# A change to a kernel

A Trainium2 kernel in Tile. Each change is traced through the code before it is run; then its result is given, and at the end why.

## The inputs

From the reference program:

~~~python
D_MODEL = 1024
BATCH = 1
SEQ = 1024
DEPTH = 1
GRID_W = 64
CTX_LEN = 256
D_MIX = D_MODEL
D_CONV = D_MIX // 2
CONV_HEADS = 8
CONV_HEAD_DIM = D_CONV // CONV_HEADS
D_CONV_H = (CONV_HEADS // 2) * CONV_HEAD_DIM
D_SSM = D_MIX - D_CONV
SSM_GROUP = 16
SSM_GROUPS = D_SSM // SSM_GROUP
SSM_STATE = 64
D_IN = 3 * D_CONV + D_SSM
D_FF = 2816
N_MOD = 9
EPS = 1e-6
DT_MIN = 1e-3
DT_MAX = 1e-1
kernel_name = "hymba_style_conv_s5_macaron_dit_block"
_drawn_inputs = setup_inputs
def setup_inputs(seed: int = 0) -> dict:
    key = jax.random.key(seed)
    ks = iter(jax.random.split(key, 40))
    f32 = jnp.float32
    def nrm(shape, scale):
        return scale * jax.random.normal(next(ks), shape, f32)
    def gain(shape):
        return 1.0 + nrm(shape, 0.05)
    L = DEPTH
    G, P, H = SSM_GROUPS, SSM_STATE, SSM_GROUP
    return {
        'x': nrm((BATCH, SEQ, D_MODEL), 1.0),
        'c': nrm((BATCH, D_MODEL), 1.0),
        'ctx': nrm((BATCH, CTX_LEN, D_MODEL), 1.0),
        'c_ctx': nrm((D_MODEL,), 1.0),
        'w_ada': nrm((L, D_MODEL, N_MOD * D_MODEL), 0.5 * D_MODEL ** -0.5),
        'b_ada': nrm((L, N_MOD * D_MODEL), 0.02),
        'ffn1_g_pre': gain((L, D_MODEL)),
        'ffn1_g_post': gain((L, D_MODEL)),
        'ffn1_w_gu': nrm((L, D_MODEL, 2 * D_FF), D_MODEL ** -0.5),
        'ffn1_w_down': nrm((L, D_FF, D_MODEL), D_FF ** -0.5),
        'mix_g_pre': gain((L, D_MODEL)),
        'mix_g_post': gain((L, D_MODEL)),
        'w_in': nrm((L, D_MODEL, D_IN), D_MODEL ** -0.5),
        'conv_w': nrm((L, 3, D_CONV), 3 ** -0.5),
        'ssm_lam_re': -0.5 + nrm((L, 2, G, P), 0.01),
        'ssm_lam_im': math.pi * jnp.arange(P, dtype=f32) + nrm((L, 2, G, P), 0.01),
        'ssm_log_dt': jax.random.uniform(next(ks), (L, 2, G), f32, math.log(DT_MIN), math.log(DT_MAX)),
        'ssm_b_re': nrm((L, 2, G, P, H), H ** -0.5),
        'ssm_b_im': nrm((L, 2, G, P, H), H ** -0.5),
        'ssm_c_re': nrm((L, 2, G, H, P), 0.5),
        'ssm_c_im': nrm((L, 2, G, H, P), 0.5),
        'ssm_d': nrm((L, D_SSM), 0.5),
        'w_glu': nrm((L, D_SSM, D_SSM), D_SSM ** -0.5),
        'b_glu': nrm((L, D_SSM), 0.02),
        'w_out': nrm((L, D_MIX, D_MODEL), D_MIX ** -0.5),
        'ffn2_g_pre': gain((L, D_MODEL)),
        'ffn2_g_post': gain((L, D_MODEL)),
        'ffn2_w_gu': nrm((L, D_MODEL, 2 * D_FF), D_MODEL ** -0.5),
        'ffn2_w_down': nrm((L, D_FF, D_MODEL), D_FF ** -0.5),
    }
def setup_inputs(seed=0):
    import zlib
    import numpy as np
    out = dict(_drawn_inputs(seed))
    spreads = {}
    factors = {'ctx': 173.64,
     'c_ctx': 41.032,
     'ffn1_g_pre': 4.784,
     'ffn1_g_post': 6.721,
     'mix_g_post': 3.53,
     'ssm_lam_re': 200.0,
     'b_glu': 55.137,
     'ffn2_g_pre': 5.712,
     'ffn2_g_post': 7.574,
     'w_glu': 2.683,
     'ssm_lam_im': 3.648,
     'ssm_log_dt': 4.189,
     'ssm_b_re': 4.015,
     'ssm_b_im': 3.853,
     'ssm_c_re': 4.018,
     'ssm_c_im': 4.025}
    for name, (base, spread) in spreads.items():
        noise = np.random.default_rng([zlib.crc32(name.encode()), seed]).standard_normal(out[name].shape)
        drawn = base * np.exp(spread * noise) if base else spread * noise
        out[name] = jnp.asarray(drawn.astype(out[name].dtype))
    for name, factor in factors.items():
        out[name] = (out[name] * factor).astype(out[name].dtype)
    return out
~~~

## The kernel

This version passes the check below. Parts that the changes do not touch are left out, as marked.

~~~python
import math
from contextlib import ExitStack
import concourse.bass as bass
import concourse.tile as tile
from concourse import mybir
from concourse.masks import make_identity
F32 = mybir.dt.float32
F32R = mybir.dt.float32r
I32 = mybir.dt.int32
AF = mybir.ActivationFunctionType
OP = mybir.AluOpType
AX = mybir.AxisListType
P = 128
D = 1024
KT = D // P
DFF = 2816
NF = DFF // P
NT = 1024
NC = 256
EPS = 1e-6
G = 32
PAIRS = G // 2
H = 16
T8 = 8
CL = NT // T8
CC = NC // T8
CS = CC + CL
PI = math.pi
BO, CO, EO, TO = 0, 512, 1024, 1664
PW = 1920
class Kernel:
    def __init__(self, tc, es, ins, out):
        self.tc = tc
        self.nc = tc.nc
        self.es = es
        self.i = ins
        self.out = out
        self.n = 0
        self.fill = None
    def nm(self, base):
        self.n += 1
        return f"{base}_{self.n}"
    def pool(self, name, bufs=1, **kw):
        return self.es.enter_context(self.tc.tile_pool(name=name, bufs=bufs, **kw))
    def t(self, pool, shape, tag, dt=F32, bufs=None):
        kw = {} if bufs is None else {"bufs": bufs}
        return pool.tile(shape, dt, tag=tag, name=self.nm(tag), **kw)
    def ps(self):
        return self.psum.tile([P, 512], F32, tag="ps", name=self.nm("ps"))
    def step(self, n=1):
        for _ in range(n):
            if self.fill is not None:
                try:
                    next(self.fill)
                except StopIteration:
                    self.fill = None
    def drain(self):
        while self.fill is not None:
            self.step()
    def load(self, dst, src):
        self.nc.sync.dma_start(dst, src)
    def tr(self, dst, src, n):
        self.nc.tensor.matmul(dst, src, self.ident[:n, :n], start=True, stop=True)
    def split(self, hi, lo, src):
        self.nc.scalar.activation(hi, src, AF.Copy)
        self.nc.vector.tensor_tensor(lo, src, hi.bitcast(F32), OP.subtract)
    def mul(self, o, a, b, e=None):
        (e or self.nc.vector).tensor_tensor(o, a, b, OP.mult)
    def add(self, o, a, b, e=None):
        (e or self.nc.vector).tensor_tensor(o, a, b, OP.add)
    def sub(self, o, a, b, e=None):
        (e or self.nc.vector).tensor_tensor(o, a, b, OP.subtract)
    def ts(self, o, a, s1, s2=None, op0=OP.mult, op1=OP.add):
        if s2 is None:
            self.nc.vector.tensor_scalar(o, a, s1, None, op0=op0)
        else:
            self.nc.vector.tensor_scalar(o, a, s1, s2, op0=op0, op1=op1)
    def stt(self, o, a, s, b, op0, op1):
        self.nc.vector.scalar_tensor_tensor(o, a, s, b, op0=op0, op1=op1)
    def setup(self):
# ... lines 81 to 83 left out
        self.psum = self.pool("psum", bufs=8, space=bass.MemoryType.PSUM)
        self.sm = self.pool("sm", bufs=8)
        self.wp = self.pool("wp", bufs=2)
        self.tp = self.pool("tp", bufs=6)
        self.hp = self.pool("hp", bufs=16)
        dr = self.dr
        self.x1d = self.t(dr, [T8, CL, D], "x1d")
# ... lines 91 to 95 left out
        self.ud = self.t(dr, [G * H, T8, CL], "ud")
# ... lines 97 to 106 left out
        pt = self.ps()
# ... lines 108 to 121 left out
        pt = self.ps()
# ... lines 123 to 142 left out
        self.modc = {}
    def ada_load(self, mod, kt, pool, tag):
        w = self.t(pool, [P, D], tag)
        self.load(w, self.i["w_ada"][0, kt * P : (kt + 1) * P, mod * D : (mod + 1) * D])
        return w
    def ada_acc(self, acc, w, kt, cond):
        s = self.scol[:, 8 * cond + kt : 8 * cond + kt + 1]
        if kt == 0:
            self.ts(acc, w, s)
        else:
            self.stt(acc, w, s, acc, OP.mult, OP.add)
    def ada_col(self, acc, mod, cond):
        nc = self.nc
        tmp = self.t(self.tp, [P, D], "t")
        nc.vector.transpose(tmp, acc)
        red = self.t(self.sm, [P, 32], "sm")
        nc.vector.tensor_reduce(
            red, tmp.rearrange("p (b j) -> p b j", j=32), axis=AX.X, op=OP.add
        )
        pt = self.ps()
        nc.tensor.matmul(pt[:, :32], self.sel, red, start=True, stop=True)
        col = self.t(self.cp, [P, KT], f"mod{mod}_{cond}")
        for q in range(4):
            r = slice(32 * q, 32 * q + 32)
            self.add(
                col[r, :],
                pt[r, :32].rearrange("p (k q) -> p q k", q=4)[:, q, :],
                self.b_ada(mod)[r, :],
            )
        self.modc[mod, cond] = col
        return col
    def ada_scale(self, mod, cond, k):
        col = self.modc[mod, cond]
        self.stt(col, col, 1.0, self.gpre(k), OP.add, OP.mult)
    def ada_gate(self, mod, cond, k, half, slot):
        col = self.modc[mod, cond]
        self.stt(col, col, 0.5 if half else 1.0, self.gpost(k), OP.mult, OP.mult)
        pt = self.ps()
        self.tr(pt[:KT, :P], col, P)
        row = self.t(self.tp, [KT, P], "t")
        self.nc.vector.tensor_copy(row, pt[:KT, :P])
        self.load(self.rowd[slot][:, :], row)
    def gate_tile(self, slot):
        g = self.t(self.tp, [P, D], "gate", bufs=1)
        self.load(
            g, self.rowd[slot].rearrange("k p -> (k p)").partition_broadcast(P)
        )
        return g
    def ada_mod(self, mod, conds):
        accs = [self.t(self.tp, [P, D], "t") for _ in conds]
        for kt in range(KT):
            w = self.ada_load(mod, kt, self.tp, "t")
            for a, cond in zip(accs, conds):
                self.ada_acc(a, w, kt, cond)
            yield
        for a, cond in zip(accs, conds):
            self.ada_col(a, mod, cond)
        yield
    def rsq(self, ss):
        v = self.t(self.sm, [P, 1], "sv")
        self.ts(v, ss, 1.0 / D, EPS)
        y = self.t(self.sm, [P, 1], "sy")
        yi = self.t(self.sm, [P, 1], "sy", dt=I32)
        self.nc.vector.tensor_scalar(
            yi, v.bitcast(I32), 1, None, op0=OP.logical_shift_right
        )
        self.nc.vector.tensor_scalar(
            y.bitcast(I32), yi, -1.0, 1597463007.0, op0=OP.mult, op1=OP.add
        )
        for _ in range(3):
            q = self.t(self.sm, [P, 1], "sq")
            self.stt(q, y, y, v, OP.mult, OP.mult)
            self.ts(q, q, -0.5, 1.5)
            z = self.t(self.sm, [P, 1], "sy")
            self.mul(z, y, q)
            y = z
        return y
    def sumsq(self, src):
        ss = self.t(self.sm, [P, 1], "ss")
        junk = self.t(self.tp, [P, D], "t2", dt=mybir.dt.bfloat16, bufs=3)
        self.nc.scalar.activation(junk, src, AF.Square, accum_out=ss)
        return ss
    def prenorm(self, xs, a, b, hi, lo):
        nc = self.nc
        n = len(xs)
        dg = self.t(self.tp, [P, n, P], "t2", bufs=3)
        for k, xt in enumerate(xs):
            r = self.rsq(self.sumsq(xt))
            self.ts(dg[:, k, :], self.ident, r)
        for kt in range(KT):
            pt = self.ps()
            for k, xt in enumerate(xs):
                nc.tensor.matmul(
                    pt[:, k * P : (k + 1) * P],
                    xt[:, kt * P : (kt + 1) * P],
                    dg[:, k, :],
                    start=True,
                    stop=True,
                )
            h = self.t(self.tp, [P, 512], "t2", bufs=3)
            h = h[:, : n * P]
            nc.scalar.activation(
                h, pt[:, : n * P], AF.Identity, scale=a[:, kt : kt + 1], bias=b[:, kt : kt + 1]
            )
            nc.vector.tensor_copy(hi(kt), h)
            self.sub(lo(kt), h, hi(kt).bitcast(F32))
    def postnorm(self, y, gate, xsrc):
        r = self.rsq(self.sumsq(y))
        xr = self.t(self.tp, [P, D], "t")
        self.load_block(xr, xsrc)
        self.stt(y, y, r, gate, OP.mult, OP.mult)
        self.add(y, y, xr)
    def load_block(self, dst, src):
        if isinstance(src, list):
            for k, s in enumerate(src):
                self.load(dst[32 * k : 32 * k + 32, :], s)
        else:
            self.load(dst, src)
    def wcols(self, w, c0, alt=None):
        raw = self.t(self.wp, [P, KT, P], "wr", bufs=4)
        self.load(raw, w[:, c0 : c0 + P].rearrange("(k p) n -> p k n", p=P))
        if alt is None:
            hi = self.t(self.wp, [P, KT, P], "wh", dt=F32R)
            lo = self.t(self.wp, [P, KT, P], "wl", dt=F32R)
        else:
            hi = self.t(alt[0], [P, KT, P], alt[1], dt=F32R)
            lo = self.t(alt[0], [P, KT, P], alt[1], dt=F32R)
        self.split(hi, lo, raw)
        return hi, lo
    def wrows(self, w, r0, alt=None):
        raw = self.t(self.wp, [P, D], "wr", bufs=4)
        self.load(raw, w[r0 : r0 + P, :])
        if alt is None:
            hi = self.t(self.wp, [P, D], "wh", dt=F32R)
            lo = self.t(self.wp, [P, D], "wl", dt=F32R)
        else:
            hi = self.t(alt[0], [P, D], alt[1], dt=F32R)
            lo = self.t(alt[0], [P, D], alt[1], dt=F32R)
        self.split(hi, lo, raw)
        return hi, lo
    def proj(self, pt, w, hi, lo, nk=KT):
        nc = self.nc
        for kt in range(nk):
            wh, wl = w[0][:, kt, :], w[1][:, kt, :]
            nc.tensor.matmul(pt, wh, hi(kt), start=kt == 0, stop=False)
            nc.tensor.matmul(pt, wh, lo(kt), start=False, stop=False)
            nc.tensor.matmul(pt, wl, hi(kt), start=False, stop=kt == nk - 1)
    def ffn_g(self, wgu, hi, lo, ntok, sget, fills, alt=None):
        nc = self.nc
        n = min(512, ntok)
        nh = ntok // n
        todo = []
        f = 0
        if alt is not None and nh == 2:
            todo = [(0, 0), (1, 0), (0, 1), (1, 1)]
            f = 2
        todo += [(g, h) for g in range(f, NF) for h in range(nh)]
        ws = {}
        for f, h in todo:
            if f not in ws:
                self.step(fills)
                ws[f] = [
                    self.wcols(wgu, f * P + q * DFF, alt if f == 1 else None) for q in range(2)
                ]
            cs = slice(h * n, (h + 1) * n)
            pg, pu = self.ps(), self.ps()
            self.proj(pg[:, :n], ws[f][0], lambda k: hi(k)[:, cs], lambda k: lo(k)[:, cs])
            self.proj(pu[:, :n], ws[f][1], lambda k: hi(k)[:, cs], lambda k: lo(k)[:, cs])
            sg = self.t(self.tp, [P, 512], "t2", bufs=3)
            nc.scalar.activation(sg[:, :n], pg[:, :n], AF.Silu)
            self.mul(sget(f)[:, cs], sg[:, :n], pu[:, :n])
    def ffn_d(self, wd, sget, t0, ntb, sspool, epilogue, fills=0):
        nc = self.nc
        n = ntb * P
        acc = [[self.ps() for _ in range(2)] for _ in range(ntb)]
        def mm(tb, k, w, ss):
            sh = ss[:, 0, tb * P : (tb + 1) * P]
            sl = ss[:, 1, tb * P : (tb + 1) * P]
            for l, r, st, sp in ((sh, w[0], True, False), (sh, w[1], False, False), (sl, w[0], False, True)):
                for q in range(2):
                    nc.tensor.matmul(
                        acc[tb][q],
                        l,
                        r[:, q * 512 : (q + 1) * 512],
                        start=st and k == 0,
                        stop=sp and k == NF - 1,
                    )
        last = []
        for k in range(NF):
            self.step(fills)
            w = self.wrows(wd, k * P)
            pool, tag = sspool(k)
            ss = self.t(pool, [P, 2, n], tag, dt=F32R)
            self.split(ss[:, 0, :], ss[:, 1, :], sget(k)[:, t0 * P : t0 * P + n])
            if k < NF - 2:
                for tb in range(ntb):
                    mm(tb, k, w, ss)
            else:
                last.append((k, w, ss))
        ys = []
        for tb in range(ntb):
            for k, w, ss in last:
                mm(tb, k, w, ss)
        for tb in range(ntb):
            y = self.t(self.tp, [P, D], "t")
            nc.scalar.activation(y[:, :512], acc[tb][0], AF.Copy)
            nc.vector.tensor_copy(y[:, 512:], acc[tb][1])
            ys.append(y)
            epilogue(t0 + tb, y)
        return ys
# ... lines 353 to 388 left out
    def cmul(self, orr, oi, ar, ai, br, bi, t1, e=None):
        self.mul(orr, ar, br, e)
        self.mul(t1, ai, bi, e)
        self.sub(orr, orr, t1, e)
        self.mul(oi, ar, bi, e)
        self.mul(t1, ai, br, e)
        self.add(oi, oi, t1, e)
    def s5_prep(self, pool, tag):
        nc, i = self.nc, self.i
        pl = nc.gpsimd
        slot = lambda shape: self.t(pool, shape, tag)
        arena = slot([P, D])
        used = [0]
        def A(n):
            v = arena[:, used[0] : used[0] + n]
            used[0] += n
            assert used[0] <= D
            return v
# ... lines 407 to 415 left out
        pt = self.ps()
# ... lines 417 to 444 left out
        for lo, n, m in ((2, 1, 1), (3, 2, 2), (5, 4, 4)):
# ... lines 446 to 514 left out
        ct = slot([P, 2, 32, H])
# ... lines 516 to 588 left out
        self.add(lag0, lag0, kt_[0:16, 1].rearrange("p a n -> p (a n)"))
        for t in range(T8):
            r = slice(t * H, t * H + H)
            if t < 7:
                self.load(self.gd[:, :, 14 - t], kt_[r, 0].rearrange("p a (q k) -> p (a q) k", q=2))
            if t > 0:
                self.load(self.gd[:, :, 7 - t], kt_[r, 1].rearrange("p a (q k) -> p (a q) k", q=2))
        self.load(self.gd[:, :, 7], lag0.rearrange("p (g k) -> p g k", k=H))
        yield
        for t in range(T8):
            r = slice(t * H, t * H + H)
            self.load(self.td[r], self.gd[:, :, 7 - t : 15 - t].rearrange("h g l k -> h g (l k)"))
        yield
        for d in range(2):
            for o in range(2):
                dps = slice(16 * d + 8 * o, 16 * d + 8 * o + 8)
                mr, mi, xt = slot([P, 8, T8, H]), slot([P, 8, T8, H]), slot([P, 8, T8, H])
                if d == 0:
                    pr, pi = pw[:, 0, 1:9, dps], pw[:, 1, 1:9, dps]
                else:
                    pr, pi = pw[:, 0, 8:0:-1, dps], pw[:, 1, 8:0:-1, dps]
                shp = [P, 8, T8, H]
                prb = pr.rearrange("p t a -> p a t").unsqueeze(3).to_broadcast(shp)
                pib = pi.rearrange("p t a -> p a t").unsqueeze(3).to_broadcast(shp)
                cr_ = ct[:, 0, dps, :].unsqueeze(2).to_broadcast(shp)
                ci_ = ct[:, 1, dps, :].unsqueeze(2).to_broadcast(shp)
                self.mul(mr, cr_, prb, pl)
                self.mul(xt, ci_, pib, pl)
                self.add(mr, mr, xt, pl)
                yield
                self.mul(mi, ci_, prb, pl)
                self.mul(xt, cr_, pib, pl)
                self.sub(mi, mi, xt, pl)
                for r, m in ((0, mr), (1, mi)):
                    c0 = CO + 256 * d + 128 * r
                    self.load(pdv[:, 8 * o : 8 * o + 8, c0 : c0 + P], m.rearrange("p a t h -> p a (t h)"))
                yield
        for r in range(2):
            for d in range(2):
                c0 = EO + 320 * d + 160 * r
                self.load(pdv[:, :, c0 : c0 + 32], e32[r][:, 16 * d : 16 * d + 16, :])
        for b in range(8):
            dps = slice(4 * b, 4 * b + 4)
            d, a0 = b // 4, 4 * (b % 4)
            er, ei, xt = slot([P, 4, 4, 32]), slot([P, 4, 4, 32]), slot([P, 4, 4, 32])
            er, ei, xt = er[:], ei[:], xt[:]
            shp = [P, 4, 4, 32]
            x0 = e32[0][:, dps, :].unsqueeze(2).to_broadcast(shp)
            x1 = e32[1][:, dps, :].unsqueeze(2).to_broadcast(shp)
            v0 = v[:, 0, 1:5, dps].rearrange("p m a -> p a m").unsqueeze(3).to_broadcast(shp)
            v1 = v[:, 1, 1:5, dps].rearrange("p m a -> p a m").unsqueeze(3).to_broadcast(shp)
            self.cmul(er, ei, x0, x1, v0, v1, xt, pl)
            for r, m in ((0, er), (1, ei)):
                c0 = EO + 320 * d + 160 * r + 32
                self.load(pdv[:, a0 : a0 + 4, c0 : c0 + P], m.rearrange("p a m n -> p a (m n)"))
            yield
    def u_ctx(self, hi, lo):
        for j in range(4):
            w = self.wcols(self.i["w_in"][0], 1536 + P * j)
            pt = self.ps()
            self.proj(pt[:, :NC], w, hi, lo)
            u = self.t(self.tp, [P, NC], "t2", bufs=3)
            self.nc.scalar.activation(u, pt[:, :NC], AF.Copy)
            self.load(self.ucd[j * P : (j + 1) * P].rearrange("p t c -> p (t c)"), u)
    def u_lat(self, hi, lo, ut):
        win = self.i["w_in"][0]
        for b in range(2):
            ws = [self.wcols(win, 1536 + P * (2 * b + j)) for j in range(2)]
            us = [self.t(self.tp, [P, NT], "t") for _ in range(2)]
            for h in range(2):
                cs = slice(512 * h, 512 * h + 512)
                for j in range(2):
                    pt = self.ps()
                    self.proj(pt, ws[j], lambda k: hi(k)[:, cs], lambda k: lo(k)[:, cs])
                    self.nc.scalar.activation(us[j][:, cs], pt, AF.Copy)
            for j in range(2):
                m = 2 * b + j
                r = slice(m * P, m * P + P)
                self.load(self.ud[r].rearrange("p t c -> p (t c)"), us[j])
                src = self.ud[r].rearrange("(g h) t c -> t h g c", h=H)
                for t in range(T8):
                    self.load(ut[t * H : t * H + H, 8 * m : 8 * m + 8, CC : CC + CL], src[t])
    def s5_pair(self, pool, a, ut, yps):
        nc, pl = self.nc, self.nc.gpsimd
        pt = self.t(pool, [P, PW], "pt", bufs=2)
        self.load(pt[:, :TO], self.pd[a])
        self.load(pt[:, TO:].rearrange("p (q n) -> p q n", q=2), self.td[:, 2 * a : 2 * a + 2, :])
        sv = []
        for d in range(2):
            bt = self.ps()
            bv = bt[:, :320].rearrange("p (r n) -> p r n", r=2)
            for q in range(2):
                g = 2 * a + q
                rhs = ut[:, g, 0:CS] if d == 0 else ut[:, g, CS + CC - 1 : CC - 1 : -1]
                for r in range(2):
                    c0 = BO + 256 * d + 128 * r + 64 * q
                    nc.tensor.matmul(
                        bv[64 * q : 64 * q + 64, r, :], pt[:, c0 : c0 + 64], rhs, start=True, stop=True
                    )
            e0 = EO + 320 * d
            er, ei = pt[:, e0 : e0 + CS], pt[:, e0 + CS : e0 + 2 * CS]
            b2 = lambda v: v.unsqueeze(1).to_broadcast([P, 2, v.shape[1]])
            p1 = self.t(pool, [P, 2, CS], "p1")
            p2 = self.t(pool, [P, 2, CS], "p2")
            z = self.t(pool, [P, 2, CS], "z")
            self.mul(p1, bv, b2(er))
            self.mul(p2, bv, b2(ei))
            self.add(z[:, 0], p1[:, 0], p2[:, 1])
            self.sub(z[:, 1], p1[:, 1], p2[:, 0])
            w = self.t(pool, [P, 2, CS], "w", bufs=2)
            r8 = self.r8[:, 16 * d + a : 16 * d + a + 1].to_broadcast([P, CS])
            for r in range(2):
                nc.vector.tensor_tensor_scan(
                    w[:, r], r8, z[:, r], 0.0, op0=OP.mult, op1=OP.add
                )
            ws = w[:, :, CC - 1 : CS - 1]
            q1 = self.t(pool, [P, 2, CL], "q1")
            q2 = self.t(pool, [P, 2, CL], "q2")
            s = self.t(pool, [P, 2, CL], f"s{d}", bufs=2)
            self.mul(q1, ws, b2(er[:, CC - 1 : CS - 1]), pl)
            self.mul(q2, ws, b2(ei[:, CC - 1 : CS - 1]), pl)
            self.sub(s[:, 0], q1[:, 0], q2[:, 1], pl)
            self.add(s[:, 1], q1[:, 1], q2[:, 0], pl)
            sv.append(s)
        for q in range(2):
            o = yps[q][:, (a % 4) * CL : (a % 4) * CL + CL]
            nc.tensor.matmul(o, pt[:, TO + P * q : TO + P * q + P], ut[:, 2 * a + q, CC : CC + CL], start=True, stop=False)
            rp = slice(64 * q, 64 * q + 64)
            for d in range(2):
                for r in range(2):
                    c0 = CO + 256 * d + 128 * r
                    s = sv[d][rp, r, :] if d == 0 else sv[d][rp, r, ::-1]
                    nc.tensor.matmul(
                        o, pt[rp, c0 : c0 + P], s, start=False, stop=d == 1 and r == 1
                    )
    def s5_out(self, pool, j, yps, zp):
        nc = self.nc
        ye = self.t(pool, [P, 4, 2, CL], "ye")
        for q in range(2):
            nc.scalar.activation(ye[:, :, q, :], yps[q].rearrange("p (a c) -> p a c", c=CL), AF.Copy)
        ydf = self.yd.rearrange("t h g c -> (t h) g c")
        self.load(ydf[:, 8 * j : 8 * j + 8, :], ye.rearrange("p a q c -> p (a q) c"))
        y = self.t(self.tp, [P, NT], "t")
        yv = y.rearrange("p (t c) -> p t c", t=T8)
        for g in range(8):
            self.load(yv[H * g : H * g + H], self.yd[:, :, 8 * j + g, :].rearrange("t h c -> h t c"))
# ... lines 735 to 743 left out
    def conv_proj(self, m, hi, lo):
        w = self.wcols(self.i["w_in"][0], P * m)
        res = []
        for h in range(2):
            cs = slice(512 * h, 512 * h + 512)
            pt = self.ps()
            self.proj(pt, w, lambda k: hi(k)[:, cs], lambda k: lo(k)[:, cs])
            res.append(pt)
        return res
    def conv(self, j, hi, lo, dst):
        nc = self.nc
        pc = self.conv_proj(4 + j, hi, lo)
        cv = self.t(self.tp, [P, NT], "t")
        for h in range(2):
            nc.scalar.activation(cv[:, 512 * h : 512 * h + 512], pc[h], AF.Copy)
        yield
        pv = self.conv_proj(8 + j, hi, lo)
        for h in range(2):
            cs = slice(512 * h, 512 * h + 512)
            self.mul(cv[:, cs], cv[:, cs], pv[h])
        w0, w1, w2 = (self.convw(w, j) for w in range(3))
        o = dst
        nc.scalar.activation(o, cv, AF.Copy, scale=w1)
        if j < 2:
            self.stt(o[:, CL:], cv[:, : NT - CL], w0, o[:, CL:], OP.mult, OP.add)
            self.stt(o[:, : NT - CL], cv[:, CL:], w2, o[:, : NT - CL], OP.mult, OP.add)
            first = lambda v: v[:, 0:CL].rearrange("p (r k) -> p r k", k=8)
            last = lambda v: v[:, NT - CL : NT].rearrange("p (r k) -> p r k", k=8)
            self.stt(first(o)[:, :, 1:], last(cv)[:, :, :7], w0, first(o)[:, :, 1:], OP.mult, OP.add)
            self.stt(last(o)[:, :, :7], first(cv)[:, :, 1:], w2, last(o)[:, :, :7], OP.mult, OP.add)
        else:
            ov = o.rearrange("p (t c) -> p t c", t=T8)
            vv = cv.rearrange("p (t c) -> p t c", t=T8)
            self.stt(ov[:, :, 8:], vv[:, :, : CL - 8], w0, ov[:, :, 8:], OP.mult, OP.add)
            self.stt(ov[:, :, : CL - 8], vv[:, :, 8:], w2, ov[:, :, : CL - 8], OP.mult, OP.add)
        yield
        pb = self.conv_proj(j, hi, lo)
        for h in range(2):
            cs = slice(512 * h, 512 * h + 512)
            self.mul(o[:, cs], o[:, cs], pb[h])
        yield
    def out_half(self, ysrc, w, evac):
        nc = self.nc
        for g in range(4):
            acc = [[self.ps() for _ in range(2)] for _ in range(2)]
            for k in range(4):
                ss = self.t(self.tp, [P, 2, 256], "t2", dt=F32R, bufs=3)
                ysrc(k, ss, slice(256 * g, 256 * g + 256))
                for tb in range(2):
                    sh = ss[:, 0, tb * P : tb * P + P]
                    sl = ss[:, 1, tb * P : tb * P + P]
                    for l, r, st, sp in (
                        (sh, w[k][0], True, False),
                        (sh, w[k][1], False, False),
                        (sl, w[k][0], False, True),
                    ):
                        for q in range(2):
                            nc.tensor.matmul(
                                acc[tb][q], l, r[:, q * 512 : q * 512 + 512],
                                start=st and k == 0, stop=sp and k == 3,
                            )
            for tb in range(2):
                evac(2 * g + tb, acc[tb])
    def run(self):
        nc, i = self.nc, self.i
        self.setup()
        self.r8 = self.t(self.cp, [P, 32], "r8")
        xs = i["x"][0].rearrange("(c t) d -> t c d", t=T8)
        os_ = self.out[0].rearrange("(c t) d -> t c d", t=T8)
        cs = i["ctx"][0].rearrange("(c t) d -> t c d", t=T8)
        cblk = lambda b: [cs[4 * b + k] for k in range(4)]
        with self.tc.tile_pool(name="fp1", bufs=22, reuse_waits="tile") as fp:
            hc = [self.t(self.hp, [P, 4, NC], "h", dt=F32R) for _ in range(4)]
            chi = lambda k: hc[k // 4][:, k % 4, :]
            clo = lambda k: hc[2 + k // 4][:, k % 4, :]
            ct = [self.t(self.tp, [P, D], "t") for _ in range(2)]
            for b in range(2):
                self.load_block(ct[b], cblk(b))
            wt = {m: [self.ada_load(m, k, fp, "s") for k in range(KT)] for m in (1, 0)}
            for cond in (1, 0):
                for m in (1, 0):
                    acc = self.t(self.tp, [P, D], "t")
                    for k in range(KT):
                        self.ada_acc(acc, wt[m][k], k, cond)
                    self.ada_col(acc, m, cond)
                    if m == 1:
                        self.ada_scale(1, cond, 0)
                if cond == 1:
                    self.prenorm(ct, self.modc[1, 1], self.modc[0, 1], chi, clo)
            def fill():
                yield from self.ada_mod(2, (1, 0))
                self.ada_gate(2, 1, 0, True, 0)
                self.ada_gate(2, 0, 0, True, 1)
                yield
                for m in (3, 4):
                    yield from self.ada_mod(m, (1, 0))
                self.ada_scale(4, 1, 1)
                self.ada_scale(4, 0, 1)
                yield from self.s5_prep(fp, "s")
                for m in (5, 6, 7, 8):
                    yield from self.ada_mod(m, (0,))
                self.ada_gate(5, 0, 1, False, 2)
                self.ada_scale(7, 0, 2)
                self.ada_gate(8, 0, 2, True, 3)
            self.fill = fill()
            sc = [self.t(fp, [P, 4, NC], "s") for _ in range(6)]
            sget = lambda f: sc[f // 4][:, f % 4, :]
            self.ffn_g(i["ffn1_w_gu"][0], chi, clo, NC, sget, 2)
            hl = [self.t(self.hp, [P, NT], "h", dt=F32R) for _ in range(16)]
            hi = lambda k: hl[k]
            lo = lambda k: hl[8 + k]
            def load_x(b):
                xt = [self.t(self.tp, [P, D], "t") for _ in range(4)]
                for k in range(4):
                    self.load(xt[k], xs[4 * b + k])
                sl = slice(512 * b, 512 * b + 512)
                self.prenorm(
                    xt, self.modc[1, 0], self.modc[0, 0], lambda k: hi(k)[:, sl], lambda k: lo(k)[:, sl]
                )
            gate = self.gate_tile(0)
            ys = self.ffn_d(
                i["ffn1_w_down"][0], sget, 0, 2, lambda k: (fp, "s"),
                lambda tb, y: self.postnorm(y, gate, cblk(tb)), 1,
            )
            for b in range(2):
                load_x(b)
            hc2 = [self.t(fp, [P, 4, NC], "s", dt=F32R) for _ in range(4)]
            chi2 = lambda k: hc2[k // 4][:, k % 4, :]
            clo2 = lambda k: hc2[2 + k // 4][:, k % 4, :]
            self.prenorm(ys, self.modc[4, 1], self.modc[3, 1], chi2, clo2)
            self.u_ctx(chi2, clo2)
            st = [self.t(fp, [P, NT], "s") for _ in range(NF)]
            self.ffn_g(i["ffn1_w_gu"][0], hi, lo, NT, lambda f: st[f], 6)
            self.drain()
            gate = self.gate_tile(1)
            hm = [self.t(self.hp, [P, NT], "h", dt=F32R) for _ in range(16)]
            mhi = lambda k: hm[k]
            mlo = lambda k: hm[8 + k]
            for b in range(2):
                def epi(tb, y):
                    self.postnorm(y, gate, xs[tb])
                    self.load(self.x1d[tb], y)
                ys = self.ffn_d(
                    i["ffn1_w_down"][0], lambda f: st[f], 4 * b, 4,
                    lambda k: (self.hp, "h") if b == 0 else (self.tp, "t") if k < 2 else (fp, "s"), epi,
                )
                sl = slice(512 * b, 512 * b + 512)
                self.prenorm(
                    ys, self.modc[4, 0], self.modc[3, 0], lambda k: mhi(k)[:, sl], lambda k: mlo(k)[:, sl]
                )
        with self.tc.tile_pool(name="mp", bufs=1, reuse_waits="tile") as mp:
            yc = [self.t(mp, [P, NT], "yc", bufs=4) for _ in range(4)]
            with self.tc.tile_pool(name="sp", bufs=1, reuse_waits="tile") as sp:
                ut = self.t(sp, [P, G, CS + CC], "ut")
                src = self.ucd.rearrange("(g h) t c -> t h g c", h=H)
                for t in range(T8):
                    for c0 in (0, CS):
                        self.load(ut[t * H : t * H + H, :, c0 : c0 + CC], src[t])
                self.u_lat(mhi, mlo, ut)
                z = []
                for j in range(4):
                    yps = [self.ps() for _ in range(2)]
                    cv = self.conv(j, mhi, mlo, yc[j])
                    for a in range(4 * j, 4 * j + 4):
                        self.s5_pair(sp, a, ut, yps)
                        next(cv, None)
                    for _ in cv:
                        pass
                    z.append(self.s5_out(sp, j, yps, (mp, f"z{j}")))
            with self.tc.tile_pool(name="qp", bufs=1, reuse_waits="tile") as qp:
                wo = [self.wrows(i["w_out"][0], k * P, (self.hp, "h")) for k in range(4)]
                part = [self.t(qp, [P, D], f"part{tb}") for tb in range(T8)]
                def csplit(k, ss, sl):
                    self.split(ss[:, 0], ss[:, 1], yc[k][:, sl])
                def cevac(tb, acc):
                    nc.scalar.activation(part[tb][:, :512], acc[0], AF.Copy)
                    nc.vector.tensor_copy(part[tb][:, 512:], acc[1])
                self.out_half(csplit, wo, cevac)
                zs = [[self.t(self.hp, [P, NT], "h", dt=F32R) for _ in range(2)] for _ in range(4)]
                for k in range(4):
                    self.split(zs[k][0], zs[k][1], z[k])
                wg = []
                for b in range(2):
                    raw = self.t(self.wp, [P, 2, 512], "wr", bufs=4)
                    self.load(raw, i["w_glu"][0, 256 * b : 256 * b + 256].rearrange("(k p) n -> p k n", p=P))
                    wh = self.t(self.wp, [P, 2, 512], "wh", dt=F32R)
# ... lines 930 to 932 left out
                wo2 = [
                    self.wrows(i["w_out"][0], (4 + k) * P, (mp, "yc") if k < 2 else (qp, f"wo{k}"))
                    for k in range(4)
                ] if False else []
                for k in range(4):
                    raw = self.t(self.wp, [P, D], "wr", bufs=4)
                    self.load(raw, i["w_out"][0, (4 + k) * P : (5 + k) * P, :])
                    pr = []
                    for r in range(2):
                        if k < 2:
                            pr.append(self.t(mp, [P, D], "yc", dt=F32R, bufs=4))
                        else:
                            pr.append(self.t(qp, [P, D], f"wo{k}{r}", dt=F32R))
                    self.split(pr[0], pr[1], raw)
                    wo2.append(pr)
                for h in range(2):
                    sl = slice(512 * h, 512 * h + 512)
                    ths = []
                    for m in range(4):
                        pt = self.ps()
                        ms = slice(m * P, m * P + P)
                        for k in range(4):
                            wh, wl = wg[k // 2][0][:, k % 2, ms], wg[k // 2][1][:, k % 2, ms]
                            nc.tensor.matmul(pt, wh, zs[k][0][:, sl], start=k == 0, stop=False)
                            nc.tensor.matmul(pt, wh, zs[k][1][:, sl], start=False, stop=False)
                            nc.tensor.matmul(pt, wl, zs[k][0][:, sl], start=False, stop=k == 3)
                        th = self.t(self.tp, [P, 512], "t2", bufs=3)
                        nc.scalar.activation(
                            th, pt, AF.Tanh, scale=0.25, bias=self.hbglu[:, m : m + 1]
                        )
                        self.stt(z[m][:, sl], th, 1.0, z[m][:, sl], OP.add, OP.mult)
                def ssplit(k, ss, sl):
                    nc.scalar.activation(ss[:, 0], z[k][:, sl], AF.Copy, scale=0.25)
                    self.stt(ss[:, 1], z[k][:, sl], 0.25, ss[:, 0].bitcast(F32), OP.mult, OP.subtract)
                gate = self.gate_tile(2)
                hf = [self.t(self.hp, [P, NT], "h", dt=F32R) for _ in range(16)]
                fhi = lambda k: hf[k]
                flo = lambda k: hf[8 + k]
                group = []
                def oevac(tb, acc):
                    y = self.t(self.tp, [P, D], "t")
                    for q in range(2):
# ... lines 975 to 987 left out
        with self.tc.tile_pool(name="fp2", bufs=22, reuse_waits="tile") as fp:
# ... lines 989 to 992 left out
                def epi2(tb, y):
                    self.postnorm(y, gate, self.x2d[tb])
                    self.load(os_[tb], y)
# ... lines 996 to 998 left out
_INS = [
# ... lines 1000 to 1006 left out
def body(tc, *args):
    ins = dict(zip(_INS, args))
    with ExitStack() as es:
        Kernel(tc, es, ins, args[len(_INS)]).run()
def kernel(**inputs):
# ... lines 1012 to 1016 left out
    for name in _INS:
        a = np.ascontiguousarray(inputs[name])
        arrays[f"in_{name}"] = a
        args.append(
            nc.dram_tensor(f"in_{name}", a.shape, mybir.dt.from_np(a.dtype), kind="ExternalInput").ap()
        )
    args.append(nc.dram_tensor("out_0", (1, NT, D), F32, kind="ExternalOutput").ap())
# ... lines 1024 to 1028 left out
~~~

## The check

Each version is built for the chip and then run in the instruction-level simulator with its race detector on. The run must end, and the outputs must be finite and agree with the reference within bounds. A version can fail by a data race, a semaphore race, a deadlock, NaN or inf, wrong values, a read of memory that it has not written, or a refusal by the build. The simulator fills memory that was never written with NaN and refuses most reads of bytes that still belong to an earlier tile. Tile gives a tile its slot at its first write; tiles of one tag take their slots in the order in which the code first writes them, while other ready work may be reordered; a deadlock over slots is found when the kernel is built.

## Change 1, to the kernel above

~~~diff
--- before.py
+++ after.py
@@ -222,7 +222,10 @@
         junk = self.t(self.tp, [P, D], "t2", dt=mybir.dt.bfloat16, bufs=3)
         self.nc.scalar.activation(junk, src, AF.Square, accum_out=ss)
         return ss
-    def prenorm(self, xs, a, b, hi, lo):
+    def prenorm(self, *a):
+        for _ in self.prenorm_g(*a):
+            pass
+    def prenorm_g(self, xs, a, b, hi, lo):
         nc = self.nc
         n = len(xs)
         dg = self.t(self.tp, [P, n, P], "t2", bufs=3)
@@ -246,6 +249,7 @@
             )
             nc.vector.tensor_copy(hi(kt), h)
             self.sub(lo(kt), h, hi(kt).bitcast(F32))
+            yield
     def postnorm(self, y, gate, xsrc):
         r = self.rsq(self.sumsq(y))
         xr = self.t(self.tp, [P, D], "t")
@@ -650,24 +654,24 @@
             u = self.t(self.tp, [P, NC], "t2", bufs=3)
             self.nc.scalar.activation(u, pt[:, :NC], AF.Copy)
             self.load(self.ucd[j * P : (j + 1) * P].rearrange("p t c -> p (t c)"), u)
-    def u_lat(self, hi, lo, ut):
+    def u_lat(self, hi, lo, b):
         win = self.i["w_in"][0]
-        for b in range(2):
-            ws = [self.wcols(win, 1536 + P * (2 * b + j)) for j in range(2)]
-            us = [self.t(self.tp, [P, NT], "t") for _ in range(2)]
-            for h in range(2):
-                cs = slice(512 * h, 512 * h + 512)
-                for j in range(2):
-                    pt = self.ps()
-                    self.proj(pt, ws[j], lambda k: hi(k)[:, cs], lambda k: lo(k)[:, cs])
-                    self.nc.scalar.activation(us[j][:, cs], pt, AF.Copy)
+        ws = [self.wcols(win, 1536 + P * (2 * b + j)) for j in range(2)]
+        us = [self.t(self.tp, [P, NT], "t") for _ in range(2)]
+        for h in range(2):
+            cs = slice(512 * h, 512 * h + 512)
             for j in range(2):
-                m = 2 * b + j
-                r = slice(m * P, m * P + P)
-                self.load(self.ud[r].rearrange("p t c -> p (t c)"), us[j])
-                src = self.ud[r].rearrange("(g h) t c -> t h g c", h=H)
-                for t in range(T8):
-                    self.load(ut[t * H : t * H + H, 8 * m : 8 * m + 8, CC : CC + CL], src[t])
+                pt = self.ps()
+                self.proj(pt, ws[j], lambda k: hi(k)[:, cs], lambda k: lo(k)[:, cs])
+                self.nc.scalar.activation(us[j][:, cs], pt, AF.Copy)
+        for j in range(2):
+            m = 2 * b + j
+            self.load(self.ud[m * P : m * P + P].rearrange("p t c -> p (t c)"), us[j])
+    def u_read(self, ut):
+        for m in range(4):
+            src = self.ud[m * P : m * P + P].rearrange("(g h) t c -> t h g c", h=H)
+            for t in range(T8):
+                self.load(ut[t * H : t * H + H, 8 * m : 8 * m + 8, CC : CC + CL], src[t])
     def s5_pair(self, pool, a, ut, yps):
         nc, pl = self.nc, self.nc.gpsimd
         pt = self.t(pool, [P, PW], "pt", bufs=2)
@@ -813,84 +817,97 @@
         cs = i["ctx"][0].rearrange("(c t) d -> t c d", t=T8)
         cblk = lambda b: [cs[4 * b + k] for k in range(4)]
         with self.tc.tile_pool(name="fp1", bufs=22, reuse_waits="tile") as fp:
+            hl = [self.t(self.hp, [P, NT], "h", dt=F32R) for _ in range(16)]
+            hi = lambda k: hl[k]
+            lo = lambda k: hl[8 + k]
+            xt = [self.t(self.tp, [P, D], "t") for _ in range(4)]
+            for k in range(4):
+                self.load(xt[k], xs[k])
+            wt = {m: [self.ada_load(m, k, fp, "s") for k in range(KT)] for m in (1, 0)}
+            for m in (1, 0):
+                acc = self.t(self.tp, [P, D], "t")
+                for k in range(KT):
+                    self.ada_acc(acc, wt[m][k], k, 0)
+                self.ada_col(acc, m, 0)
+            self.ada_scale(1, 0, 0)
+            for b in range(2):
+                if b:
+                    xt = [self.t(self.tp, [P, D], "t") for _ in range(4)]
+                    for k in range(4):
+                        self.load(xt[k], xs[4 * b + k])
+                sl = slice(512 * b, 512 * b + 512)
+                self.prenorm(
+                    xt, self.modc[1, 0], self.modc[0, 0], lambda k: hi(k)[:, sl], lambda k: lo(k)[:, sl]
+                )
+            def fill():
+                for m in (1, 0):
+                    acc = self.t(self.tp, [P, D], "t")
+                    for k in range(KT):
+                        self.ada_acc(acc, wt[m][k], k, 1)
+                    self.ada_col(acc, m, 1)
+                    yield
+                self.ada_scale(1, 1, 0)
+                for m in (2, 3, 4):
+                    yield from self.ada_mod(m, (1, 0))
+                self.ada_gate(2, 1, 0, True, 0)
+                self.ada_gate(2, 0, 0, True, 1)
+                self.ada_scale(4, 1, 1)
+                self.ada_scale(4, 0, 1)
+                for m in (5, 6, 7, 8):
+                    yield from self.ada_mod(m, (0,))
+                self.ada_gate(5, 0, 1, False, 2)
+                self.ada_scale(7, 0, 2)
+                self.ada_gate(8, 0, 2, True, 3)
+            self.fill = fill()
+            st = [self.t(fp, [P, NT], "s") for _ in range(NF)]
+            self.ffn_g(i["ffn1_w_gu"][0], hi, lo, NT, lambda f: st[f], 4)
+            self.drain()
+            gate = self.gate_tile(1)
             hc = [self.t(self.hp, [P, 4, NC], "h", dt=F32R) for _ in range(4)]
             chi = lambda k: hc[k // 4][:, k % 4, :]
             clo = lambda k: hc[2 + k // 4][:, k % 4, :]
             ct = [self.t(self.tp, [P, D], "t") for _ in range(2)]
             for b in range(2):
                 self.load_block(ct[b], cblk(b))
-            wt = {m: [self.ada_load(m, k, fp, "s") for k in range(KT)] for m in (1, 0)}
-            for cond in (1, 0):
-                for m in (1, 0):
-                    acc = self.t(self.tp, [P, D], "t")
-                    for k in range(KT):
-                        self.ada_acc(acc, wt[m][k], k, cond)
-                    self.ada_col(acc, m, cond)
-                    if m == 1:
-                        self.ada_scale(1, cond, 0)
-                if cond == 1:
-                    self.prenorm(ct, self.modc[1, 1], self.modc[0, 1], chi, clo)
-            def fill():
-                yield from self.ada_mod(2, (1, 0))
-                self.ada_gate(2, 1, 0, True, 0)
-                self.ada_gate(2, 0, 0, True, 1)
-                yield
-                for m in (3, 4):
-                    yield from self.ada_mod(m, (1, 0))
-                self.ada_scale(4, 1, 1)
-                self.ada_scale(4, 0, 1)
-                yield from self.s5_prep(fp, "s")
-                for m in (5, 6, 7, 8):
-                    yield from self.ada_mod(m, (0,))
-                self.ada_gate(5, 0, 1, False, 2)
-                self.ada_scale(7, 0, 2)
-                self.ada_gate(8, 0, 2, True, 3)
-            self.fill = fill()
+            self.prenorm(ct, self.modc[1, 1], self.modc[0, 1], chi, clo)
+            for b in range(2):
+                def epi(tb, y):
+                    self.postnorm(y, gate, xs[tb])
+                    self.load(self.x1d[tb], y)
+                self.ffn_d(
+                    i["ffn1_w_down"][0], lambda f: st[f], 4 * b, 4, lambda k: (self.hp, "h"), epi
+                )
+            self.fill = self.s5_prep(fp, "s")
             sc = [self.t(fp, [P, 4, NC], "s") for _ in range(6)]
             sget = lambda f: sc[f // 4][:, f % 4, :]
             self.ffn_g(i["ffn1_w_gu"][0], chi, clo, NC, sget, 2)
-            hl = [self.t(self.hp, [P, NT], "h", dt=F32R) for _ in range(16)]
-            hi = lambda k: hl[k]
-            lo = lambda k: hl[8 + k]
-            def load_x(b):
-                xt = [self.t(self.tp, [P, D], "t") for _ in range(4)]
-                for k in range(4):
-                    self.load(xt[k], xs[4 * b + k])
-                sl = slice(512 * b, 512 * b + 512)
-                self.prenorm(
-                    xt, self.modc[1, 0], self.modc[0, 0], lambda k: hi(k)[:, sl], lambda k: lo(k)[:, sl]
-                )
+            self.drain()
             gate = self.gate_tile(0)
+            hm = [self.t(self.hp, [P, NT], "h", dt=F32R) for _ in range(16)]
+            mhi = lambda k: hm[k]
+            mlo = lambda k: hm[8 + k]
+            def mix_in():
+                for b in range(2):
+                    for _ in range(4):
+                        yield
+                    xt = [self.t(fp, [P, D], "s") for _ in range(4)]
+                    for k in range(4):
+                        self.load(xt[k], self.x1d[4 * b + k])
+                    sl = slice(512 * b, 512 * b + 512)
+                    yield from self.prenorm_g(
+                        xt, self.modc[4, 0], self.modc[3, 0], lambda k: mhi(k)[:, sl], lambda k: mlo(k)[:, sl]
+                    )
+            self.fill = mix_in()
             ys = self.ffn_d(
                 i["ffn1_w_down"][0], sget, 0, 2, lambda k: (fp, "s"),
-                lambda tb, y: self.postnorm(y, gate, cblk(tb)), 1,
+                lambda tb, y: self.postnorm(y, gate, cblk(tb)), 2,
             )
-            for b in range(2):
-                load_x(b)
             hc2 = [self.t(fp, [P, 4, NC], "s", dt=F32R) for _ in range(4)]
             chi2 = lambda k: hc2[k // 4][:, k % 4, :]
             clo2 = lambda k: hc2[2 + k // 4][:, k % 4, :]
             self.prenorm(ys, self.modc[4, 1], self.modc[3, 1], chi2, clo2)
+            self.u_lat(mhi, mlo, 0)
             self.u_ctx(chi2, clo2)
-            st = [self.t(fp, [P, NT], "s") for _ in range(NF)]
-            self.ffn_g(i["ffn1_w_gu"][0], hi, lo, NT, lambda f: st[f], 6)
-            self.drain()
-            gate = self.gate_tile(1)
-            hm = [self.t(self.hp, [P, NT], "h", dt=F32R) for _ in range(16)]
-            mhi = lambda k: hm[k]
-            mlo = lambda k: hm[8 + k]
-            for b in range(2):
-                def epi(tb, y):
-                    self.postnorm(y, gate, xs[tb])
-                    self.load(self.x1d[tb], y)
-                ys = self.ffn_d(
-                    i["ffn1_w_down"][0], lambda f: st[f], 4 * b, 4,
-                    lambda k: (self.hp, "h") if b == 0 else (self.tp, "t") if k < 2 else (fp, "s"), epi,
-                )
-                sl = slice(512 * b, 512 * b + 512)
-                self.prenorm(
-                    ys, self.modc[4, 0], self.modc[3, 0], lambda k: mhi(k)[:, sl], lambda k: mlo(k)[:, sl]
-                )
         with self.tc.tile_pool(name="mp", bufs=1, reuse_waits="tile") as mp:
             yc = [self.t(mp, [P, NT], "yc", bufs=4) for _ in range(4)]
             with self.tc.tile_pool(name="sp", bufs=1, reuse_waits="tile") as sp:
@@ -899,7 +916,8 @@
                 for t in range(T8):
                     for c0 in (0, CS):
                         self.load(ut[t * H : t * H + H, :, c0 : c0 + CC], src[t])
-                self.u_lat(mhi, mlo, ut)
+                self.u_lat(mhi, mlo, 1)
+                self.u_read(ut)
                 z = []
                 for j in range(4):
                     yps = [self.ps() for _ in range(2)]
~~~

### Trace

1. The diff, hunk by hunk.
 - `prenorm` becomes a wrapper that exhausts a generator `prenorm_g`, with a `yield` after each `kt`. Tags: "t2", "ps" and the "sm" pool.
 - `u_lat` takes one half `b` and only writes `self.ud`; `u_read` loads `ut` from `ud`. Tags: "t", "wr", "wh", "wl", "ps".
 - `run`, first block: latent `hl` (16 "h"), `xt` (4 "t"), `wt` (16 "s"), cond 0 modulation, a new `fill`, and the latent `ffn_g` with `st` (22 "s").
 - `run`, second block: `hc`, `ct`, the latent `ffn_d` with `ss` in "h", then `s5_prep` as fill beside the context `ffn_g` with `sc` (6 "s").
 - `run`, third block: `mix_in` as fill beside the context `ffn_d`, reading `x1d` and writing `hm`; then `hc2`, `u_lat(..., 0)`, `u_ctx`.
 - `sp` block: `u_lat(..., 1)`, then `u_read(ut)`.

2. Wrapper. Does every visible caller of `prenorm` pass positional arguments? The printed calls pass five, and `prenorm_g` takes five after `self`. The lambdas capture `sl`, but `prenorm` finishes inside the call, before `sl` moves. The body of `oevac` is partly left out, so its call is not judged.

3. "t" at the start (6 slots). Four `xt` are written by loads; then `acc` for m=1 is the fifth and `tmp` in `ada_col` the sixth. `tmp` ends at the `tensor_reduce`, and `acc` at `nc.vector.transpose(tmp, acc)`. For m=0 the same two slots return, so the peak is exactly 6 of 6 and every release precedes the next request in code order. For b=1 the four new `xt` follow the whole of `prenorm` for b=0. It fits with no slot to spare.

4. "s" around the first fill (22 slots). `wt` holds 16. With `fills` = 4, f=0 runs four steps before any `sget(0)` write: step 1 does m=1 cond 1, step 2 does m=0 cond 1, and these are the last readers of `wt`. Steps 3 and 4 enter `ada_mod(2, ...)`, which uses "t". So `st[0]` is first written after all readers of `wt` in code order, and `st` then reaches 22 of 22 at f=21. Does the fill ask for another "s" while `st` grows? `ada_mod` loads with `self.tp, "t"`, and `s5_prep` has left this fill. No request stands behind `st`.

5. First fill, "t" and completion. Two accumulators plus rotating `w` tiles fit in 6; the latent `ffn_g` takes "t2" only. Yields number 2 + 27 + 36 = 65, against 4·22 = 88 steps, and `self.drain()` follows anyway. Thus `modc[1,1]`, `modc[0,1]`, `modc[3..4, 0..1]` and the rows in slots 0 to 3 are all issued before `gate_tile(1)`. `ada_scale(1, 1, 0)` comes after both columns exist. `modc[1,0]` is scaled once, by `self.ada_scale(1, 0, 0)`, ahead of its first use.

6. "h" (16 slots). `hl` fills all 16 until `ffn_g` ends. `hc` then takes 4 and lives until the context `ffn_g`. The latent `ffn_d` puts `ss` [P, 2, 512] into the remaining 12; at most the two kept in `last` plus the current one are needed. `hm` needs 16: its first write is in `mix_in`, issued after the context `ffn_g`, the last reader of `hc`. The release comes first in code order, so no cycle forms.

7. Latent `ffn_d`. `acc` is 4·2 = 8 banks, all of "ps"; `self.fill` is None there, so nothing asks for a ninth. The `y` tiles end with `self.load(self.x1d[tb], y)`, since the returned list is no longer used. `epi` reads `gate` while it still names slot 1 (cond 0); the rebinding to `gate_tile(0)` comes later, and the single "gate" slot is free by then.

8. `s5_prep` on "s". Could it exceed 22 beside `sc`? Parts of its body are left out, so its own peak cannot be formed, but the two placements can be compared step by step. Before, 9 + 1 + 18 = 28 yields preceded it, so it began at f=14 with `sc[0..3]` live, and it later met all six plus `ss` in "s". Now its step s falls at f = (s−1)//2: step 1 meets no `sc`, step 13 (f=6) meets two where the old order met five or six, and a late step or the drain meets at most six. All `st` readers precede it. At each of its steps it has at least as many slots as in the version stated to pass. PSUM neighbours are the same `pg` and `pu`.

9. `mix_in` trip count. Two steps per k: steps 1 to 4 are bare yields; step 5 (k=2) loads four `xt` from `x1d[0..3]`, builds `dg` and does kt=0; step 12 (k=5) does kt=7. Steps 13 to 16 are bare, 17 (k=8) starts b=1, 24 (k=11) does its kt=7, and 25 (k=12) raises StopIteration. It is complete before k=21, so all 16 `hm` tiles have both column halves before `u_lat`. The captured `sl` is local to `mix_in` and changes only after the first `prenorm_g` is exhausted.

10. Slots during `mix_in`. "s": 6 `sc` + 4 `xt` + a few `ss`, below 22. "ps": 4 accumulators plus rotating `pt` within 8. "t2" (3): `dg` stays live across several k, with one `h` or `junk` beside it; `ffn_d` itself takes no "t2" until its epilogue, after step 25. Two of three suffice.

11. `x1d` read. Are rows written before the read? Both latent `ffn_d` calls have issued stores to `x1d[0..7]`. Two DMAs on one queue are not ordered, as the Trainium skill's DMA page says, so a completion wait is needed; `x1d` is a tile of the `dr` pool, and Tile tracks its write-then-read and emits that wait. Index `4 * b + k` gives the same token blocks as the old `ys`.

12. Context tail. `ys` are two "t" tiles with gate slot 0 (cond 1). `hc2` takes 4 "s". `u_lat(mhi, mlo, 0)` keeps two `wh` and two `wl`, exactly the two slots of each tag, and two "t"; `u_ctx` rotates after it. `ys` end at the `prenorm` before.

13. `ud`. b=0 writes rows 0 to 255 and b=1 rows 256 to 511; `u_read` then visits m = 0 to 3, so g slices 0:8 to 24:32 cover all 32 groups in columns 32 to 159. The context columns 0:32 and 160:192 come from `ucd`, written by `u_ctx`. Each byte of `ut` has a writer before `s5_pair`.

14. Operands and space. No tag gains a larger tile: `xt` in "s" is 4 KiB like `st`. `prenorm_g` feeds F32 SBUF tiles to TensorE and PSUM to ScalarE, as the PSUM access rules in the Trainium skill allow.

15. Weighing. Riskiest are the `x1d` reload in `mix_in`, closed by `self.load(self.x1d[tb], y)` being a tracked store to a `dr` tile, and "t" at 6 of 6, closed by the end of `acc` and `tmp` inside `ada_col`. No place leads to a failure; the forecast is a pass, the residual doubt lying in the unprinted parts of `s5_prep`.

Verdict before the run: it passes the check (chance of passing: 85 in 100).

### Result

The version passed the check.

## Why change 1 passed

A near version deadlocked:

~~~text
DeadlockException: Deadlock detected!
Tile gate_1392_7858 (needed by I-7859, InstDMACopy from kernel.py::61) is waiting for a slot of tag 'gate' of pool 'tp' (bufs=1); all of that tag's slots are held by gate_608_3580.
Tile ps_895_4904 (needed by I-4905, InstMatmult from kernel.py::235) is waiting for a slot of tag 'ps' of pool 'psum' (bufs=8); all of that tag's slots are held by ps_838_4637, ps_839_4638, ps_840_4639, ps_841_4640, ps_842_4641, ps_843_4642, ps_844_4643, ps_845_4644.
Tile wh_920_5028 (needed by I-5030, InstActivation from kernel.py::65) is waiting for a slot of tag 'wh' of pool 'wp' (bufs=2); all of that tag's slots are held by wh_912_4962, wh_916_4995.
[cut]
~~~

From that version to this one (the hunks that bear on the fault; 2 others are left out):

~~~diff
--- before.py
+++ after.py
@@ -860,30 +864,17 @@
             self.drain()
             gate = self.gate_tile(1)
-            hm = [self.t(self.hp, [P, NT], "h", dt=F32R) for _ in range(16)]
-            mhi = lambda k: hm[k]
-            mlo = lambda k: hm[8 + k]
-            hc = [self.t(fp, [P, 4, NC], "s", dt=F32R) for _ in range(4)]
+            hc = [self.t(self.hp, [P, 4, NC], "h", dt=F32R) for _ in range(4)]
             chi = lambda k: hc[k // 4][:, k % 4, :]
             clo = lambda k: hc[2 + k // 4][:, k % 4, :]
-            def ctx_in():
-                for _ in range(6):
-                    yield
-                ct = [self.t(fp, [P, D], "s") for _ in range(2)]
-                for b in range(2):
-                    self.load_block(ct[b], cblk(b))
-                self.prenorm(ct, self.modc[1, 1], self.modc[0, 1], chi, clo)
+            ct = [self.t(self.tp, [P, D], "t") for _ in range(2)]
+            for b in range(2):
+                self.load_block(ct[b], cblk(b))
+            self.prenorm(ct, self.modc[1, 1], self.modc[0, 1], chi, clo)
             for b in range(2):
                 def epi(tb, y):
                     self.postnorm(y, gate, xs[tb])
                     self.load(self.x1d[tb], y)
-                if b:
-                    self.fill = ctx_in()
-                ys = self.ffn_d(
-                    i["ffn1_w_down"][0], lambda f: st[f], 4 * b, 4,
-                    lambda k: (self.hp, "h") if b == 0 else (self.tp, "t") if k < 2 else (fp, "s"), epi, b,
-                )
-                sl = slice(512 * b, 512 * b + 512)
-                self.prenorm(
-                    ys, self.modc[4, 0], self.modc[3, 0], lambda k: mhi(k)[:, sl], lambda k: mlo(k)[:, sl]
+                self.ffn_d(
+                    i["ffn1_w_down"][0], lambda f: st[f], 4 * b, 4, lambda k: (self.hp, "h"), epi
                 )
             self.fill = self.s5_prep(fp, "s")
@@ -893,7 +884,22 @@
             self.drain()
             gate = self.gate_tile(0)
+            hm = [self.t(self.hp, [P, NT], "h", dt=F32R) for _ in range(16)]
+            mhi = lambda k: hm[k]
+            mlo = lambda k: hm[8 + k]
+            def mix_in():
+                for b in range(2):
+                    for _ in range(4):
+                        yield
+                    xt = [self.t(fp, [P, D], "s") for _ in range(4)]
+                    for k in range(4):
+                        self.load(xt[k], self.x1d[4 * b + k])
+                    sl = slice(512 * b, 512 * b + 512)
+                    yield from self.prenorm_g(
+                        xt, self.modc[4, 0], self.modc[3, 0], lambda k: mhi(k)[:, sl], lambda k: mlo(k)[:, sl]
+                    )
+            self.fill = mix_in()
             ys = self.ffn_d(
                 i["ffn1_w_down"][0], sget, 0, 2, lambda k: (fp, "s"),
-                lambda tb, y: self.postnorm(y, gate, cblk(tb)), 1,
+                lambda tb, y: self.postnorm(y, gate, cblk(tb)), 2,
             )
             hc2 = [self.t(fp, [P, 4, NC], "s", dt=F32R) for _ in range(4)]
~~~

The place likeliest to break is a norm issued as fill inside `ffn_d`, because each of its eight `kt` trips asks for a "ps" bank.

The near version did this at `ntb` = 4. There `acc` takes 4·2 = 8 banks, all of the tag, and `ctx_in` ran `self.prenorm(ct, ...)` after six bare yields, at k=6 with one step per k. The message names the pair: `ps_895_4904` waits while `ps_838_4637` to `ps_845_4644` hold the tag. Those eight are released only after the matmuls up to k=21. Counting tile names gives `wh_912` and `wh_916` as k=6 and k=7, and `wh_920` as k=8, so k=6 never released its weights. Likely link: `ss` of k=6 is first written in "s" after `hc`, and `hc` is written only behind the blocked bank. `gate_1392` is a later consequence.

Now `ct` is normed before the loop. The latent call ends `lambda k: (self.hp, "h"), epi`, so fills is 0, and `self.fill` is None after the drain. `mix_in` runs instead beside `sget, 0, 2`, where `acc` takes four banks and leaves four to rotate.

The deciding rule: a fill that needs a bank cannot run beside accumulators that hold all eight, and the build deadlocks when those accumulations in turn wait behind that fill's tiles.

The trace in hindsight. Steps 7 and 10 decided it: eight banks with no fill, four with one.

Step 8 is false twice. "At each of its steps it has at least as many slots" fails at step 33, if unseen yields reach it: the old order stood at k=16 of `ffn_d` with two `sc` left, the new at f=16 with four. "PSUM neighbours are the same `pg` and `pu`": from step 17 the old order ran beside `ffn_d` and its four `acc` banks.

Step 5's "takes "t2" only" holds within `tp`; `ffn_g` also takes "wr", "wh", "wl" and "ps".

Steps 8 and 11 rest on left-out lines, the `s5_prep` body and the `dr` pool. The pass shows that neither place broke the build or the simulator run; a chip was not run.

To carry over. When norm work is moved into a fill of an accumulating loop, add the loop's open PSUM accumulators to the banks the fill requests, and check whether the later accumulations wait behind that fill's tiles.
